# A change to a kernel

A Trainium2 kernel in raw Bass. Each change is traced through the code before it is run; then its result is given, and at the end why.

## The inputs

From the reference program:

~~~python
D_MODEL = 1024
BATCH = 1
SEQ = 256
DEPTH = 2
N_HEADS = 16
HEAD_DIM = D_MODEL // N_HEADS
D_FF = ((8 * D_MODEL // 3 + 127) // 128) * 128
CONV_WIDTH = 3
CHUNK = 64
Q_BLOCK = 128
N_A_LAYERS = DEPTH // 2
N_B_LAYERS = DEPTH - N_A_LAYERS
RMS_EPS = 1e-6
FORGET_BIAS = 3.0
N_MIXERS = 2
N_ATTN_LAYERS = (DEPTH + 1) // 2
N_REC_LAYERS = DEPTH // 2
HEAD_DIM_2 = 64
N_HEADS_2 = D_MODEL // HEAD_DIM_2
N_KV_HEADS = 2
GROUP = N_HEADS_2 // N_KV_HEADS
ATTN_WIDTH = N_HEADS_2 * HEAD_DIM_2
KV_WIDTH = N_KV_HEADS * HEAD_DIM_2
ATTN_IN = 2 * ATTN_WIDTH + 2 * KV_WIDTH
WINDOW = 128
ATTN_BLOCK = 128
ROPE_THETA = 500000.0
ROPE_DIM = HEAD_DIM_2 // 4
REC_HEADS = 8
REC_KEY_DIM = 128
REC_VALUE_DIM = D_MODEL // REC_HEADS
FORGET_DIM = REC_HEADS * REC_KEY_DIM
REC_WIDTH = REC_HEADS * REC_VALUE_DIM
REC_IN = 2 * FORGET_DIM + 2 * REC_WIDTH
REC_CHUNK = 32
NORM_EPS = 1e-6
_drawn_inputs = setup_inputs
def setup_inputs(seed=0):
    out = dict(first_inputs(seed))
    for name, value in second_inputs(seed + 1).items():
        if name != "x":
            out[name + "_2"] = value
    return out
def setup_inputs(seed=0):
    import zlib
    import numpy as np
    out = dict(_drawn_inputs(seed))
    spreads = {}
    factors = {'pre_norm_w_2': 3.141,
     'post_norm_w_2': 4.831,
     'attn_sinks_2': 5.254,
     'rec_lb_logits_2': 2.802,
     'rec_gnorm_w_2': 27.207,
     'attn_b_out_2': 8.0}
    for name, (base, spread) in spreads.items():
        noise = np.random.default_rng([zlib.crc32(name.encode()), seed]).standard_normal(out[name].shape)
        drawn = base * np.exp(spread * noise) if base else spread * noise
        out[name] = __import__('jax').numpy.asarray(drawn.astype(out[name].dtype))
    for name, factor in factors.items():
        out[name] = (out[name] * factor).astype(out[name].dtype)
    return out
~~~

## The kernel

This version passes the check below. Parts that the changes do not touch are left out, as marked.

~~~python
from contextlib import ExitStack
import numpy as np
import concourse.bass as bass
from concourse import mybir
F32 = mybir.dt.float32
F32R = mybir.dt.float32r
BF16 = mybir.dt.bfloat16
I32 = mybir.dt.int32
I8 = mybir.dt.int8
ALU = mybir.AluOpType
ACT = mybir.ActivationFunctionType
AX = mybir.AxisListType
P = 128
D = 1024
T = 256
TT = T // P
KT = D // P
H = 16
DH = D // H
FF = 2816
NJ = FF // 256
# ... lines 22 to 28 left out
UNIT = 2048
RAW = 3
HL = 3
EARLY = 1
# ... lines 33 to 53 left out
PV = {}
_c = 0
for _name, _n in [("sb_pre", 8), ("kv", 8), ("fox_pre", 8), ("ffn_pre0", 8), ("ffn_pre1", 8), ("at_pre", 8),
                  ("rec_pre", 8), ("bz", 8), ("lb0", 8), ("lb1", 8), ("conv", 2 * 22 * 2 * 4)]:
# ... lines 58 to 64 stand in the diff
        def sem(name):
            return ctx.enter_context(nc.semaphore(name))
        raw = sb("raw", [P, RAW, UNIT])
        w_hi = sb("w_hi", [P, HL, UNIT], F32R)
        w_lo = sb("w_lo", [P, HL, UNIT], F32R)
        xT = sb("xT", [P, KT, 2, T], F32R)
        xT_hi, xT_lo = xT[:, :, 0, :], xT[:, :, 1, :]
# ... lines 72 to 81 left out
        ident = sb("ident", [P, P])
# ... lines 83 to 107 left out
        rsum = sb("rsum", [P, 2, H, 2])
        lbv = sb("lbv", [P, 5, KT])
        rst = sb("rst", [P, 6, TT * REC_H])
        psC = ctx.enter_context(nc.psum_tensor("psC", [P, 4, 512], F32))
# ... lines 112 to 119 stand in the diff
        half_lo = sem("half_lo")
        tiles_lo = sem("tiles_lo")
        chunk_lo = sem("chunk_lo")
        first_x = sem("first_x")
# ... lines 124 to 126 left out
        hi_done = sem("hi_done")
# ... lines 128 to 177 left out
        block = ctx.enter_context(nc.Block())
        def region(at, n):
            return arena[:, at:at + n]
        def heads2(ap):
# ... lines 182 to 188 stand in the diff
        def up_bank(e, a):
            return (2 * (e % 2) + 2 + a) % 4
        st_khi, st_klo = ([heads2(o[:, :, :].rearrange("p k t -> p (k t)")[:, 5 * T:8 * T])] * 6
                          + [heads2(x[:, 768 * i:768 * i + 768]) for i in range(2)] for o, x in zip((oT_hi, oT_lo), flat))
        wf_sb = region(4608, KT * H).rearrange("p (k n) -> p k n", k=KT)
        wf_hi, wf_lo = (wf_r[:, i, :].rearrange("p (k n) -> p k n", k=KT) for i in range(2))
        ftmp = arena[0:H, 9984:10752].rearrange("p (i t) -> p i t", t=T)
        f_bias = region(3840, 384 * H).rearrange("p (h n) -> p h n", h=H)
        f_rows = nc.dram_tensor("f_rows", (H, T), F32, kind="Internal").ap()
        cv = region(0, 2048).rearrange("p (b g a t) -> p b g a t", b=2, g=2, a=2)
        ge = region(2048, 1024).rearrange("p (b n) -> p b n", b=2)
        gf = region(3072, 512)
        xs = region(3584, 1024).rearrange("p (g a t) -> p g a t", g=2, a=2)
        x_low = region(9344, 1024).rearrange("p (g a t) -> p g a t", g=2, a=2)
        qk_tok = region(2304, 2304).rearrange("p (t w) -> p t w", t=TT)
        kdup = region(4608, 512).rearrange("p (t g r d) -> p t g r d", t=TT, g=2, r=2)
        rtmp = region(5120, 1152).rearrange("p (i n d) -> p i n d", i=4, d=ROPE_HALF)
        bin_bc = region(6272, 1280)
# ... lines 207 to 209 left out
        gate_th = region(10112, 512).rearrange("p (a t) -> p a t", a=2)
        gated_t = region(10624, 512).rearrange("p (b n) -> p b n", b=2)
        half_bz = region(11136, KT)
        neg_sink = region(11144, H)
        keep_f = region(0, 2048)
        kk = region(2048, 2048)
        X = [region(4096, 2048), region(6144, 2048)]
        sc_diag = region(8192, 2048)
        sc_cross = region(10240, 1024)
# ... lines 219 to 225 left out
        cross_banks = psD[:, 2:4, :]
# ... lines 227 to 230 left out
        def window_out(p):
            return psD[:, 2 * (p % 2):2 * (p % 2) + 2, 384:512]
        def group_out(w, g):
            return psD[:, 0, :] if g == 3 else psC[:, ((3, 1, 2), (1, 3, 2))[w][g], :]
# ... lines 235 to 244 left out
        def col(name, i=0, n=1):
            return pv[:, PV[name] + i:PV[name] + i + n]
        def bank(e, b):
            return psC[:, 2 * (e % 2) + b, :]
        def unit_hi(u):
            return w_hi[:, u % HL, :]
        def unit_lo(u):
            return w_lo[:, u % HL, :]
# ... lines 253 to 262 left out
        def o_bank(i, tt, c):
            if i in (0, 2, 4):
                return psC[:, 2 * tt + 1 - c, :]
            return psD[:, 2 * tt + c, :]
        def xpart(n, b):
            if n % 2:
                return psD[:, b, :]
            return psC[:, 2 * ((E_FIRST[n] + 1) % 2) + b, :] if b < 2 else psD[:, b - 2, :]
        PLACE = [(1, 0), (2, 0), (0, 0), (0, 1), (3, 0), (3, 1), (2, 1), (1, 1)]
        def xtile(n, k):
            b, i = PLACE[k] if n % 2 else (k // 2, k % 2)
            return xpart(n, b)[:, i * T:i * T + T]
        def kv_tile(k, tt):
            return (xpart(4, tt) if k < 4 else psD[:, tt, :])[:, P * (k % 4):P * (k % 4) + P]
        def bank_turned(n, k):
            last = (0, 1, 3, 3, 5, 5, 6, 7)[k] if n % 2 else k | 1
            return KT * TT * (n - 1) + KT + last + 1
        def spread_bank(n):
            return psD[:, 0 if n % 2 else 3, 0:T]
# ... lines 282 to 286 left out
            return ap.rearrange("p (b two m) -> p b two m", two=2, m=m)
        def bc(ap2, n):
            return ap2.unsqueeze(2).to_broadcast([ap2.shape[0], ap2.shape[1], n])
        PRE = {"sb": 0, "ffn0": 1, "fox": 2, "ffn1": 3, "at": 4, "rec": 5}
# ... lines 291 to 300 stand in the diff
            sp.dma_start(raw[:, 2, :], stream[2]).then_inc(raw_loaded[2], 16)
            sp.dma_start(pos_i[:, :], pos).then_inc(pos_loaded, 16)
            def load(u, slot):
                sp.wait_ge(lo_done, u - RAW + 1)
                sp.dma_start(raw[:, slot, :], stream[u]).then_inc(raw_loaded[slot], 16)
            whole = NU // RAW
            with sp.Fori(1, whole) as i:
# ... lines 308 to 311 left out
            for tt in range(TT):
                for c in range(2):
                    if (tt, c) == (1, 1):
                        sp.wait_ge(last_rows_new, 1)
                        sp.dma_start(out[0, P:2 * P, 512:768], h[:, 1, 512:768]).then_inc(stored, 16)
                    sp.wait_ge(h_new, 2 * TT * 5 + 2 * tt + c + 1)
                    cols = slice(768 if (tt, c) == (1, 1) else 512 * c, 512 * c + 512)
                    sp.dma_start(out[0, tt * P:tt * P + P, cols], h[:, tt, cols]).then_inc(stored, 16)
            sp.wait_ge(stored, 16 * (2 * TT + 1))
        @block.gpsimd
        def _(pool):
            nc.gpsimd.memset(ident[:, :], 0.0).then_inc(pool_step, 1)
            pool.wait_ge(pool_step, 1)
            nc.gpsimd.affine_select(out=ident[:, :], in_=ident[:, :], compare_op=ALU.not_equal, fill=1.0, base=0,
# ... lines 326 to 377 left out
            for dst, src in ((wf_sb, wf), (bf_sb[:, :], bf), (sink_bc[:, :], sinks.partition_broadcast(P)), (gn_bc[:, :], gnorm.partition_broadcast(P))):
                pool.dma_start(dst, src).then_inc(small_loaded, 16)
            pool.dma_start(gbc[:, :], post_g[0].partition_broadcast(P)).then_inc(gbc_loaded, 16)
            pool.dma_start(pv[:, PV["conv"]:NPV], pvec[:, PV["conv"]:NPV]).then_inc(conv_loaded, 16)
            def next_gain(i):
                pool.wait_ge(h_new, 2 * TT * i)
                pool.dma_start(gbc[:, :], post_g[i].partition_broadcast(P)).then_inc(gbc_loaded, 16)
# ... lines 385 to 395 left out
            def forget_bias():
# ... lines 397 to 399 left out
                for g in range(4):
                    heads_ = slice(4 * g, 4 * g + 4)
                    pool.dma_start(f_bias[:, heads_, P:384], f_rows[heads_, :].partition_broadcast(P)).then_inc(forget_spread[g], 16)
                for g in range(4):
                    heads_ = slice(4 * g, 4 * g + 4)
# ... lines 405 to 408 left out
            for i in range(1, 4):
# ... lines 410 to 413 left out
                if i == 3:
                    pool.dma_start(bin_bc, b_in.partition_broadcast(P)).then_inc(bias_loaded, 16)
                    pool.dma_start(bout_row, b_out.partition_broadcast(33)).then_inc(bias_loaded, 16)
# ... lines 417 to 423 left out
            for tt in range(TT):
                r = slice(tt * REC_H, tt * REC_H + REC_H)
# ... lines 426 to 430 left out
        def _(act):
# ... lines 432 to 437 left out
            def split_hi(u, slot, raw_slot, loads, peeled):
# ... lines 439 to 441 left out
                nc.scalar.activation(w_hi[:, slot, :], raw[:, raw_slot, :], ACT.Copy).then_inc(hi_done, 1)
# ... lines 443 to 446 left out
            def split_quarter(u, q):
                cols = slice(512 * q, 512 * q + 512)
# ... lines 449 to 452 left out
                ins = nc.scalar.activation(w_hi[:, u % HL, cols], raw[:, u % RAW, cols], ACT.Copy)
                if q == 3:
                    ins.then_inc(hi_done, 1)
                    nsplit[0] = u + 1
            def split_half(u, i):
                cols = slice(1024 * i, 1024 * i + 1024)
# ... lines 459 to 461 left out
                    act.wait_ge(unit_done, u - HL + 1)
                nc.scalar.activation(w_hi[:, u % HL, cols], raw[:, u % RAW, cols], ACT.Copy).then_inc(hi_done if i else half_hi, 1)
                if i:
# ... lines 465 to 476 stand in the diff
                                     accum_out=st[:, n, c, tt:tt + 1]).then_inc(norm_ss, 1)
            def junk(tt, c):
# ... lines 479 to 492 stand in the diff
                        pre_square(n, 0, 1)
                    if n in SECOND and b in (1, 2):
                        pre_square(n, 1, b - 1)
                    for k in (2 * b, 2 * b + 1):
                        act.wait_ge(xT_turned, bank_turned(n, k))
                        rows = slice(P if n % 2 and k == 0 else 0, T)
                        ins = nc.scalar.activation((oT_hi if n == 2 else xT_hi)[:, k, rows], xtile(n, k)[:, rows], ACT.Copy,
                                                   scale=col(gain, k))
# ... lines 501 to 505 left out
            def pre_square(n, tt, c):
# ... lines 507 to 510 left out
                nc.scalar.activation(junk(tt, c), h[:, tt, 512 * c:512 * c + 512], ACT.Square, scale=D ** -0.5,
# ... lines 512 to 515 left out
            def first_tile_early(n, gain):
                act.wait_ge(xT_turned, KT * TT * (n - 1) + KT)
                nc.scalar.activation(xT_hi[:, 0, 0:P], xtile(n, 0)[:, 0:P], ACT.Copy, scale=col(gain, 0)).then_inc(early_x, 1)
                pre_square(n, 0, 0)
            def kv_x(tt):
                for k in range(KT):
                    if k % 4 == 0:
                        act.wait_ge(xT_turned, KT * TT * 3 + KT * tt + k + 4)
                    ins = nc.scalar.activation(xT_hi[:, k, tt * P:tt * P + P], kv_tile(k, tt), ACT.Copy, scale=col("at_pre", k))
                    if tt == 0:
                        ins.then_inc(kv_rows_hi, 1)
                    elif k == 0:
                        ins.then_inc(first_x, 1)
                    elif k % 2:
                        ins.then_inc(xT_hi_done, 1)
            def keys_x(b):
                act.wait_ge(xT_lo_done, xt_base(2) + b + 1)
                for k in (2 * b, 2 * b + 1):
                    ins = nc.scalar.activation(xT_hi[:, k, :], xpart(2, b)[:, (k % 2) * T:(k % 2) * T + T], ACT.Copy, scale=col("kv", k))
# ... lines 535 to 541 left out
            def evac(name, c, dst, n):
                chunk_wait(name, c)
                act.wait_ge(row_scale, TT * n + 2)
                nc.scalar.activation(dst, bank(E0[name] + c, 1), ACT.Copy, scale=st[:, 2 * n, 4, 1:2]).then_inc(chunk_freed_s, 1)
            def rec_values(c):
                chunk_wait("rec_i", c)
                act.wait_ge(row_scale, TT * 5 + 2)
                for tt in range(TT):
                    ins = nc.scalar.activation(vt[:, tt, 512 * c:512 * c + 512], bank(E0["rec_i"] + c, tt), ACT.Copy,
                                               scale=st[:, 10, 4, tt:tt + 1])
                ins.then_inc(chunk_freed_s, 1)
            def conv_ffn(layer):
# ... lines 554 to 557 left out
                def centre(j, par):
                    for g in range(2):
                        act.wait_ge(f["scaled"], 2 * j + g + 1)
                        for a in range(2):
                            at = PV["conv"] + layer * 176 + (2 * j + a) * 8 + g * 4
                            ins = nc.scalar.activation(cv[:, par, g, a, :], xs[:, g, a, :], ACT.Identity,
                                                       scale=pv[:, bass.ds(at + 2, 1)], bias=pv[:, bass.ds(at + 3, 1)])
                        ins.then_inc(f["centre"], 1)
                def lower(j, up_done):
                    for g in range(2):
# ... lines 568 to 572 left out
                        nc.scalar.activation(x_low[:, g], psC[:, at:at + 2, T:2 * T], ACT.Copy).then_inc(f["lower"], 1)
# ... lines 574 to 577 left out
                def gate_hi(j, par, peeled):
# ... lines 579 to 581 left out
                    nc.scalar.activation(gT_hi[:, par].rearrange("p a t -> p (a t)"), gf, ACT.Copy).then_inc(f["g_hi"], 1)
# ... lines 583 to 602 left out
                with act.Fori(0, (NJ - 5) // 2) as i:
                    for par in range(2):
                        j = 2 * i + (3 + par)
                        def split(k):
                            first = u0 + 3 * (3 + par) + k
# ... lines 608 to 618 left out
            def stick():
# ... lines 620 to 629 left out
                def probs(p):
# ... lines 631 to 633 left out
                    nc.scalar.activation(st_prob[p % 2], psD[:, 2 * (p % 2):2 * (p % 2) + 2, 0:384], ACT.Exp).then_inc(s["exp"], 1)
                def out_hi(g):
                    act.wait_ge(s["out"], g + 1)
                    nc.scalar.activation(oT_hi[:, 2 * g:2 * g + 2, :].rearrange("p k t -> p (k t)"), group_out(0, g), ACT.Copy).then_inc(s["ohi"], 1)
# ... lines 638 to 672 left out
            def probs_turned(w, p):
# ... lines 674 to 677 left out
                nc.scalar.activation(pair_pT[w][p % 2], psD[:, 2 * (p % 2):2 * (p % 2) + 2, 0:384], ACT.Copy).then_inc(s["pT"], 1)
            def fox():
                s = sm[0]
                u0 = U0["fox_k0"]
                def out_hi(g):
                    act.wait_ge(s["out"], g + 1)
                    nc.scalar.activation(oT_hi[:, 2 * g:2 * g + 2, :].rearrange("p k t -> p (k t)"), group_out(1, g), ACT.Copy).then_inc(s["ohi"], 1)
# ... lines 685 to 705 left out
            def window():
                s = sm[1]
                u0 = U0["at_z"]
                def gate_tanh(i):
# ... lines 710 to 712 left out
                    for a in range(2):
                        nc.scalar.activation(gate_th[:, a, :], zT[:, 2 * i + a, :], ACT.Tanh, bias=half_bz[:, 2 * i + a:2 * i + a + 1],
                                             scale=0.5)
# ... lines 716 to 719 left out
                def out_hi(p):
                    act.wait_ge(s["gated"], p + 1)
                    nc.scalar.activation(oT_hi[:, p, :], gated_t[:, p % 2, :], ACT.Copy).then_inc(s["ohi"], 1)
# ... lines 723 to 766 left out
            act.dma_start(pv[:, 0:PV["conv"]], pvec[:, 0:PV["conv"]]).then_inc(pv_loaded, 16)
# ... lines 768 to 775 left out
            nc.scalar.activation(neg_tri_r[:, :], neg_tri[:, :], ACT.Copy).then_inc(consts_act, 1)
            act.wait_ge(ones_made, 1)
            nc.scalar.activation(neg_ones_r[:, :], neg_ones[:, :], ACT.Copy).then_inc(consts_act, 1)
# ... lines 779 to 789 left out
            nc.scalar.activation(wf_hi, wf_sb, ACT.Copy).then_inc(consts_act, 1)
# ... lines 791 to 822 left out
            nc.scalar.activation(bout, bout_row, ACT.Copy, scale=-1.0).then_inc(bias_split, 1)
# ... lines 824 to 833 left out
            nc.scalar.activation(lbv[:, 2, :], lbv[:, 0, :], ACT.Sigmoid, scale=-1.0).then_inc(rec["bounds"], 1)
            def sigmoids(c):
# ... lines 836 to 838 left out
                nc.scalar.activation(kk[:, half], LV[:, half], ACT.Sigmoid, scale=-1.0).then_inc(rec["sigmoid"], 1)
# ... lines 840 to 857 left out
            def copy_blocks(n):
# ... lines 859 to 861 left out
                if m < 64:
                    for at in range(0, P, 2 * m):
                        local = at % 64 // 2
                        src = psD[at:at + m, level_bank(n), :].rearrange("p (g t) -> p g t", t=32)[:, :, local:local + m]
                        ins = nc.scalar.activation(tiles[at:at + m, :, at + m:at + 2 * m], src, ACT.Copy)
                else:
                    for h in range(2):
                        src = psD[64 * h:64 * h + 64, 0, :].rearrange("p (g t) -> p g t", t=m)
                        ins = nc.scalar.activation(tiles[0:64, 8 * h:8 * h + 8, 64:P], src, ACT.Copy)
# ... lines 871 to 881 left out
            nc.scalar.activation(sc_cross, cross_banks.rearrange("p b n -> p (b n)"), ACT.Copy).then_inc(rec["crossed"], 1)
            def out_squares(tt):
                act.wait_ge(rec["o"], tt + 1)
                for b in range(2):
                    at = tt * D + 512 * b
                    nc.scalar.activation(X[0][:, at:at + 512], psD[:, 2 * tt + b, :], ACT.Square).then_inc(rec["osq"], 1)
            def out_hi(b):
                for tt in range(TT):
                    act.wait_ge(rec["turned"], 2 * b + tt + 1)
                    nc.scalar.activation(oT_hi[:, 4 * b:4 * b + 4, tt * P:tt * P + P], blocks4(turned_bank(tt, b)),
                                         ACT.Copy).then_inc(rec["ohi"], 1)
# ... lines 893 to 905 left out
        def _(dve):
# ... lines 907 to 912 left out
            def magnitude(dst, src):
                return V.tensor_scalar(dst.bitcast(I32), src.bitcast(I32), 0x7FFFFFFF, None, ALU.bitwise_and)
            nsplit = [0]
            def split_lo(u, slot, raw_slot):
                dve.wait_ge(hi_done, u + 1)
                V.tensor_tensor(w_lo[:, slot, :], raw[:, raw_slot, :], w_hi[:, slot, :].bitcast(F32),
# ... lines 919 to 923 left out
            def split_quarter(u, q):
                cols = slice(512 * q, 512 * q + 512)
                if q == 0:
                    assert u == nsplit[0]
                    dve.wait_ge(hi_done, u + 1)
                ins = V.tensor_tensor(w_lo[:, u % HL, cols], raw[:, u % RAW, cols], w_hi[:, u % HL, cols].bitcast(F32), ALU.subtract)
# ... lines 930 to 932 left out
            def split_half(u, i):
                cols = slice(1024 * i, 1024 * i + 1024)
                if i:
                    dve.wait_ge(hi_done, u + 1)
# ... lines 937 to 939 left out
                V.tensor_tensor(w_lo[:, u % HL, cols], raw[:, u % RAW, cols], w_hi[:, u % HL, cols].bitcast(F32),
# ... lines 941 to 943 left out
            def split_chunk(u, c):
                dve.wait_ge(hi_done, u + 1)
                part = [a[:, b, :].rearrange("p (k n) -> p k n", k=2)[:, :, 512 * c:512 * c + 512]
                        for a, b in ((w_lo, u % HL), (raw, u % RAW), (w_hi, u % HL))]
                V.tensor_tensor(part[0], part[1], part[2].bitcast(F32), ALU.subtract).then_inc(lo_done if c else chunk_lo, 1)
                nsplit[0] = u + 1
            def split_tiles(u, i):
                cols = slice(1024 * i, 1024 * i + 1024)
                dve.wait_ge(hi_done, u + 1)
                V.tensor_tensor(w_lo[:, u % HL, cols], raw[:, u % RAW, cols], w_hi[:, u % HL, cols].bitcast(F32),
                                ALU.subtract).then_inc(lo_done if i else tiles_lo, 1)
                nsplit[0] = u + 1
            def early_quarter(u, q):
                cols = slice(512 * q, 512 * q + 512)
                if q == 3:
# ... lines 959 to 965 stand in the diff
                at = slice(tt, tt + 1)
                dve.wait_ge(norm_ss, squares(n, tt, 0))
                V.tensor_scalar(st[:, n, 2, at], st[:, n, 0, at], EPS, None, ALU.add).then_inc(norm_half, 1)
            def row_mean(n, tt):
                at = slice(tt, tt + 1)
                dve.wait_ge(norm_ss, squares(n, tt, 1))
# ... lines 972 to 982 stand in the diff
            def pre(n, gain):
                for b in range(4):
                    if n in SECOND and b == 2:
                        pre_means(n)
                    dve.wait_ge(xT_hi_done, xt_base(n) + b + 1)
                    for k in (2 * b, 2 * b + 1):
                        hi, lo = (oT_hi, oT_lo) if n == 2 else (xT_hi, xT_lo)
                        ins = V.scalar_tensor_tensor(lo[:, k, :], xtile(n, k), col(gain, k),
# ... lines 991 to 994 left out
            def kv_x_lo(tt, ks):
                for k in ks:
                    if tt == 0 and k % 4 == 0:
                        dve.wait_ge(kv_rows_hi, k + 4)
                    elif tt and k % 4 == 0:
                        dve.wait_ge(xT_hi_done, xt_base(4) + k // 2 + 2)
                    rows = slice(tt * P, tt * P + P)
                    ins = V.scalar_tensor_tensor(xT_lo[:, k, rows], kv_tile(k, tt), col("at_pre", k), xT_hi[:, k, rows].bitcast(F32),
# ... lines 1003 to 1005 left out
                    elif k % 2:
# ... lines 1007 to 1011 left out
            def pre_diagonals(n):
# ... lines 1013 to 1015 left out
                for tt in range(TT):
                    V.tensor_scalar(scale_diag[:, tt * P:tt * P + P], ident[:, :], st[:, 2 * n, 4, tt:tt + 1], None,
# ... lines 1018 to 1021 left out
            def post(i):
                n = 2 * i + 1
                dve.wait_ge(gbc_loaded, 16 * (i + 1))
                def gain(tt, c):
                    cols = slice(512 * c, 512 * c + 512)
                    dve.wait_ge(norm_ss, squares(n, tt, c))
                    V.tensor_tensor(hn[:, tt, cols], o_bank(i, tt, c), gbc[:, cols], ALU.mult).then_inc(norm_gain, 1)
                def update(tt, c):
                    cols = slice(512 * c, 512 * c + 512)
                    dve.wait_ge(norm_gain, 2 * TT * i + 2 * tt + c + 1)
                    dve.wait_ge(norm_scale, TT * i + tt + 1)
                    V.scalar_tensor_tensor(h[:, tt, cols], hn[:, tt, cols], st[:, n, 4, tt:tt + 1], h[:, tt, cols], ALU.mult,
# ... lines 1034 to 1047 left out
                if i < 5:
                    dve.wait_ge(norm_gain, 2 * TT * i + 3)
                    dve.wait_ge(norm_scale, TT * i + 2)
                    first = 256 if i % 2 else P
                    for cols, signal in ((slice(0, first), first_rows), (slice(first, 512), h_new)):
                        V.scalar_tensor_tensor(h[:, 1, cols], hn[:, 1, cols], st[:, n, 4, 1:2], h[:, 1, cols], ALU.mult,
# ... lines 1054 to 1071 left out
            def evac_features(name, c, dst, scale=None, signal=None, first=0):
                chunk_wait(name, c)
                for b in range(2):
                    k = 4 * (c - first) + 2 * b
                    src, out_ = along(bank(E0[name] + c, b)), dst[:, k:k + 2, :]
                    if scale is None:
                        ins = V.tensor_tensor(out_, src, row_bc, ALU.mult)
                    else:
                        ins = V.scalar_tensor_tensor(out_, src, scale, row_bc, ALU.mult, ALU.mult)
# ... lines 1081 to 1086 left out
            def conv_ffn(layer):
# ... lines 1088 to 1143 left out
                with dve.Fori(0, (NJ - 5) // 2) as i:
                    for par in range(2):
                        j = 2 * i + (3 + par)
                        def split(k):
                            first = u0 + 3 * (3 + par) + k
# ... lines 1149 to 1159 left out
            def stick():
# ... lines 1161 to 1169 left out
                def keep(p):
                    dve.wait_ge(s["ln"], p + 1)
                    part = st_soft[p % 2]
                    V.scalar_tensor_tensor(part, psD[:, 2 * (p % 2):2 * (p % 2) + 2, 0:384], 0.0, part, ALU.max, ALU.add).then_inc(s["kept"], 1)
# ... lines 1174 to 1310 left out
            def copy_turned():
# ... lines 1312 to 1314 left out
                V.tensor_copy(kT[:, 0:2, :].rearrange("p k t -> p (k t)"), psD[:, 2, :]).then_inc(rope["copied"], 1)
# ... lines 1316 to 1501 left out
            V.tensor_tensor(lbv[:, 0, :], col("lb1", 0, 8), col("lb0", 0, 8), ALU.subtract).then_inc(rec["bound"], 1)
# ... lines 1503 to 1591 left out
            def out_mean(tt):
                r = slice(tt * REC_H, tt * REC_H + REC_H)
# ... lines 1594 to 1600 left out
            def out_scaled(tt):
                dve.wait_ge(rec["oscale"], tt + 1)
                for b in range(2):
                    at = tt * REC_H + 4 * b
                    V.tensor_tensor(blocks4(X[1][:, tt * D + 512 * b:tt * D + 512 * b + 512]), blocks4(psD[:, 2 * tt + b, :]),
                                    rst[:, 2, at:at + 4].unsqueeze(2).to_broadcast([P, 4, P]), ALU.mult).then_inc(rec["scaled"], 1)
            def out_gated(b):
                dve.wait_ge(rec["gate"], b + 1)
                dve.wait_ge(rec["scaled"], 2 * TT)
                for tt in range(TT):
                    at = slice(tt * D + 512 * b, tt * D + 512 * b + 512)
# ... lines 1612 to 1636 left out
        def _(pe):
# ... lines 1638 to 1642 left out
            def stay_warm(out, count, constant):
                for _ in range(count):
                    MM(out, constant[:, :], constant[:, :], start=True, stop=True, skip_group_check=True)
            def transposes(n, tt, ks):
                for k in ks:
# ... lines 1648 to 1651 left out
                    elif k in ((0, 4), (1 if n % 2 else 2, 4))[tt]:
                        pe.wait_ge(h_new, 2 * (TT * (n - 1) + tt) + k // 4 + 1)
                    tile = kv_tile(k, tt) if n == 4 else xtile(n, k)[:, tt * P:tt * P + P]
                    nc.tensor.transpose(tile, h[:, tt, k * P:k * P + P], ident[:, :]).then_inc(xT_turned, 1)
# ... lines 1656 to 1662 stand in the diff
                    return
                stay_warm(xpart(n, 3)[:, T + P:2 * T], 10, neg_tri_r)
                transposes(n, 1, range(4))
            def spread_scales(n):
# ... lines 1667 to 1683 left out
            def features_half(u, uslot, e, half, xt):
                hi = w_hi[:, uslot, :].rearrange("p (k n) -> p k n", k=4)
                lo = w_lo[:, uslot, :].rearrange("p (k n) -> p k n", k=4)
# ... lines 1687 to 1695 left out
            def up_wide(u, uslot, half, e, half_done, banks_free):
                hi = w_hi[:, uslot, :].rearrange("p (k n) -> p k n", k=4)
                lo = w_lo[:, uslot, :].rearrange("p (k n) -> p k n", k=4)
# ... lines 1699 to 1770 left out
            def narrow_first(u, e, xt, n):
                hi, lo = (a(u).rearrange("p (k n) -> p k n", k=KT) for a in (unit_hi, unit_lo))
                def rounded(tt, ks):
                    out, rows = bank(e, tt)[:, 0:256], slice(tt * P, tt * P + P)
# ... lines 1775 to 1781 left out
                def remainders(tt, ks):
                    out, rows = bank(e, tt)[:, 0:256], slice(tt * P, tt * P + P)
# ... lines 1784 to 1802 left out
            def tokens_rounded_first(u, outs, half, xt):
                hi, lo = (a(u).rearrange("p (k n) -> p k n", k=4) for a in (unit_hi, unit_lo))
                pe.wait_ge(hi_done, u + 1)
                for tt in range(TT):
                    rows = slice(tt * P, tt * P + P)
# ... lines 1808 to 1812 left out
                for tt in range(TT):
                    rows = slice(tt * P, tt * P + P)
# ... lines 1815 to 1824 left out
            def quartered(u, e, xt):
                hi, lo = (a(u).rearrange("p (k n) -> p k n", k=KT) for a in (unit_hi, unit_lo))
                outs_ = [bank(e, 0)[:, a * T:a * T + T] for a in range(2)]
                def weights_lo(b):
                    if b < 3:
                        pe.wait_ge(quarter_lo, 3 * u + b + 1)
                    else:
                        pe.wait_ge(lo_done, u + 1)
                def weights_hi(b):
                    if b < 3:
                        pe.wait_ge(quarter_hi, 3 * u + b + 1)
                    else:
                        pe.wait_ge(hi_done, u + 1)
                def rounded(b):
                    weights_hi(b)
                    for k in (2 * b, 2 * b + 1):
                        if u == 0:
                            x_k_wait(0, k)
# ... lines 1843 to 1862 left out
            def conv_ffn(layer):
                f, u0, e0 = ffn[layer], U0[f"ffn{layer}"], E0[f"ffn{layer}"]
                xt = (xT_hi, xT_lo)
                pre_n = 1 + 2 * layer
                def down_part(d, u, uslot, par, tt, c, first=False, last=False):
                    hi = w_hi[:, uslot, :].rearrange("p (k n) -> p k n", k=2)
                    lo = w_lo[:, uslot, :].rearrange("p (k n) -> p k n", k=2)
# ... lines 1870 to 1874 left out
                    for k in range(2):
                        ins = product3(psD[:, 2 * tt + c, :],
                                       (gT_hi[:, par, k, tt * P:tt * P + P], gT_lo[:, par, k, tt * P:tt * P + P]),
                                       (hi[:, k, 512 * c:512 * c + 512], lo[:, k, 512 * c:512 * c + 512]),
                                       start=(first and k == 0), stop=(last and k == 1))
                    return ins
                def down(d, u, uslot, par, first):
                    for tt in range(TT):
                        for c in range(2):
                            ins = down_part(d, u, uslot, par, tt, c, first)
# ... lines 1885 to 1901 left out
                with pe.Fori(0, (NJ - 5) // 2) as i:
                    for par in range(2):
                        j0 = 3 + par
                        first = u0 + 3 * j0 - 1
                        for half in range(2):
                            up_wide(first + half + 6 * i, (first + half) % HL, half, e0, f["upper"], banks_free(2 * i + j0))
                        down(2 * i + (j0 - 1), first + 2 + 6 * i, (first + 2) % HL, (j0 - 1) % 2, False)
# ... lines 1909 to 1923 left out
            def features_piece(e, u, part):
# ... lines 1925 to 1930 left out
                for k in range(4 * half, 4 * half + 4):
                    ins = product3(out, (hi[:, k, a * P:a * P + P], lo[:, k, a * P:a * P + P]), (xT_hi[:, k, :], xT_lo[:, k, :]),
# ... lines 1933 to 1935 left out
            def values_piece(e, u0, part):
# ... lines 1937 to 1943 left out
                rows = slice(tt * P, tt * P + P)
# ... lines 1945 to 1970 left out
            def turn_probs(w, p):
                s = sm[w]
                pe.wait_ge(s["norm"], p + 1)
                for r in range(2):
                    for b in range(3):
                        cols = slice(P * b, P * b + P)
# ... lines 1977 to 1985 left out
            def stick():
# ... lines 1987 to 2011 left out
                def outs_group(g):
                    pe.wait_ge(s["prob"], 2 * g + 2)
                    pe.wait_ge(chunk_freed_s, S_FREED[E0[f"sb_v{g // 2}"]])
                    for i in range(2):
                        p, cols = 2 * g + i, group_out(0, g)[:, i * T:i * T + T]
                        o = [cols[DH * r:DH * r + DH] for r in range(2)]
                        first = [(2 * p + r) * DH for r in range(2)]
# ... lines 2019 to 2028 left out
                def first_rounded(e, u):
                    wait_banks(e)
                    pe.wait_ge(hi_done, u + 1)
# ... lines 2032 to 2104 left out
            def fox():
# ... lines 2106 to 2124 left out
                def outs_group(g):
                    pe.wait_ge(s["pT"], 2 * g + 2)
                    pe.wait_ge(chunk_freed_s, S_FREED[E0[f"fox_v{g // 2}"]])
                    for i in range(2):
                        p, cols = 2 * g + i, group_out(1, g)[:, i * T:i * T + T]
                        o = [cols[DH * r:DH * r + DH] for r in range(2)]
                        first = [(2 * p + r) * DH for r in range(2)]
# ... lines 2132 to 2355 left out
            def outputs(tt):
# ... lines 2357 to 2360 left out
                for g in range(REC_H):
                    o = psD[:, 2 * tt + g // 4, P * (g % 4):P * (g % 4) + P]
# ... lines 2363 to 2369 left out
            def turn_outputs(b):
                pe.wait_ge(chunk_freed_v, V_FREED[E0["rec_z"] + b])
                pe.wait_ge(chunk_freed_s, S_FREED[E0["rec_z"] + b])
                for tt in range(TT):
                    pe.wait_ge(rec["gated"], 2 * b + tt + 1)
                    for k in range(4):
                        ins = nc.tensor.transpose(turned_bank(tt, b)[:, P * k:P * k + P],
                                                  X[1][:, tt * D + 512 * b + k * P:tt * D + 512 * b + k * P + P], ident[:, :])
# ... lines 2378 to 2416 left out
def whole_loads(u):
    return u // RAW + (u % RAW >= EARLY)
def xt_base(n):
    return 4 * n
def column_units(w):
    n = w.shape[1] // 512
    return np.ascontiguousarray(w.reshape(2, 4, P, n, 512).transpose(3, 0, 2, 1, 4)).reshape(2 * n, P, UNIT)
def narrow_units(w):
    n = w.shape[1] // 256
    return np.ascontiguousarray(w.reshape(KT, P, n, 256).transpose(2, 1, 0, 3)).reshape(n, P, UNIT)
def ffn_units(up, down):
    cols = np.stack([up[:, :FF].reshape(D, NJ, 256), up[:, FF:].reshape(D, NJ, 256)], axis=2)
    ups = column_units(cols.reshape(D, NJ * 512)).reshape(NJ, 2, P, UNIT)
    downs = down.reshape(NJ, 2, P, D).transpose(0, 2, 1, 3).reshape(NJ, P, UNIT)
# ... lines 2431 to 2434 left out
    return np.stack(order)
def per_partition(v):
    return v.reshape(-1, P).T
def kernel(**a):
    import concourse.bacc as bacc
    from concourse.bass_utils import run_bass_kernel_spmd
    a = {k: np.asarray(v) for k, v in a.items()}
# ... lines 2442 to 2444 left out
    sb_qk = np.stack([narrow_units(w_sb[:, D * i:D * i + D]) for i in range(2)], axis=1).reshape(2, 4, P, UNIT)
    sb_v = column_units(w_sb[:, 2 * D:]).reshape(2, 2, P, UNIT)
    sb_qkv = np.concatenate([sb_qk, sb_v], axis=1).reshape(12, P, UNIT)
    fox_kv = np.concatenate([narrow_units(w_kvf[:, :D]).reshape(2, 2, P, UNIT),
                             column_units(w_kvf[:, D:2 * D]).reshape(2, 2, P, UNIT)], axis=1).reshape(8, P, UNIT)
    stream = np.concatenate([
# ... lines 2451 to 2456 left out
    conv = np.concatenate([a["conv_w"], a["conv_b"][:, None, :]], axis=1)
    conv = conv.reshape(2, 4, 2, FF // P, P).transpose(4, 0, 3, 2, 1).reshape(P, -1)
    pvec = np.concatenate([
        per_partition(a["sb_pre_g"][0]), per_partition(a["kv_norm_g"]), per_partition(a["fox_pre_g"][0]),
        per_partition(a["ffn_pre_g"][0]), per_partition(a["ffn_pre_g"][1]), per_partition(a["pre_norm_w_2"][0]),
        per_partition(a["pre_norm_w_2"][1]), per_partition(a["attn_b_in_2"][0][D + 256:]),
# ... lines 2463 to 2471 stand in the diff
    arrays = {k: np.ascontiguousarray(v) for k, v in arrays.items()}
    nc = bacc.Bacc("TRN2", target_bir_lowering=False, num_devices=1)
    args = [nc.dram_tensor(k, v.shape, mybir.dt.from_np(v.dtype), kind="ExternalInput").ap() for k, v in arrays.items()]
    out = nc.dram_tensor("out", (1, T, D), F32, kind="ExternalOutput").ap()
    build(nc, *args, out)
    r = run_bass_kernel_spmd(nc, [arrays], core_ids=[0])
    return r.results[0]["out"]
~~~

## The check

Each version is built for the chip and then run in the instruction-level simulator with its race detector on. The run must end, and the outputs must be finite and agree with the reference within bounds. A version can fail by a data race, a semaphore race, a deadlock, NaN or inf, wrong values, a read of memory that it has not written, or a refusal by the build. The simulator fills memory that was never written with NaN and refuses most reads of bytes that still belong to an earlier tile.

## Change 1, to the kernel above

~~~diff
--- before.py
+++ after.py
@@ -58,7 +58,7 @@
     PV[_name] = _c
     _c += _n
 NPV = _c
-def build(nc, stream, x_feat, pvec, post_g, x_in, wf, bf, b_in, b_out, sinks, gnorm, pos, out):
+def build(nc, stream, first, pvec, post_g, x_in, wf, bf, b_in, b_out, sinks, gnorm, pos, out):
     with ExitStack() as ctx:
         def sb(name, shape, dt=F32):
             return ctx.enter_context(nc.sbuf_tensor(name, shape, dt))
@@ -112,8 +112,7 @@
         psD = ctx.enter_context(nc.psum_tensor("psD", [P, 4, 512], F32))
         psD_rows = psD[:, :, :].rearrange("p (t b) n -> p t (b n)", t=TT)
         raw_loaded = [sem(f"raw_loaded{i}") for i in range(RAW)]
-        feat_loaded = [sem(f"feat_loaded{i}") for i in range(2)]
-        early_loaded = [sem(f"early_loaded{i}") for i in range(2)]
+        early_loaded = [sem(f"early_loaded{q}") for q in range(4)]
         quarter_hi = sem("quarter_hi")
         quarter_lo = sem("quarter_lo")
         half_hi = sem("half_hi")
@@ -182,7 +181,7 @@
             return ap.rearrange("p (h n) -> p h n", h=2)
         st_soft = [heads2(region(768 * i, 768)) for i in range(2)]
         st_prob = [heads2(region(1536 + 768 * i, 768)) for i in range(2)]
-        xq = region(6144, KT * T).rearrange("p (k t) -> p k t", k=KT)
+        early = region(6144, 4096).rearrange("p (q n) -> p q n", q=4)
         pair_p = [region(768 * i, 768).rearrange("p (h n) -> p h n", h=2) for i in range(3)]
         pair_pT = [[region(at + 768 * i, 768).rearrange("p (h n) -> p h n", h=2) for i in range(2)] for at in (2304, 8576)]
         flat = [xT[:, 4 * i:4 * i + 4].rearrange("p k i t -> p (k i t)") for i in range(2)]
@@ -291,10 +290,8 @@
         LEVELS = [1, 2, 4, 8, 16, 32, 64]
         @block.sync
         def _(sp):
-            for i in range(2):
-                cols = slice(1024 * i, 1024 * i + 1024)
-                sp.dma_start(xq[:, 4 * i:4 * i + 4, :], x_feat[:, 4 * i:4 * i + 4, :]).then_inc(feat_loaded[i], 16)
-                sp.dma_start(raw[:, 0, cols], stream[0, :, cols]).then_inc(early_loaded[i], 16)
+            for q in range(4):
+                sp.dma_start(early[:, q, :], first[q]).then_inc(early_loaded[q], 16)
             sp.dma_start(raw[:, 1, :], stream[1]).then_inc(raw_loaded[1], 16)
             for tt in range(TT):
                 sp.dma_start(h[:, tt, :], x_in[0, tt * P:tt * P + P, :]).then_inc(x_loaded[tt], 16)
@@ -465,12 +462,10 @@
                     nsplit[0] = u + 1
             def early_quarter(u, q):
                 cols = slice(512 * q, 512 * q + 512)
-                if u < EARLY:
-                    if q % 2 == 0:
-                        act.wait_ge(early_loaded[q // 2], 16)
-                elif q == 0:
+                if u and q == 0:
                     act.wait_ge(raw_loaded[u], 16)
-                nc.scalar.activation(w_hi[:, u, cols], raw[:, u, cols], ACT.Copy).then_inc(hi_done if q == 3 else quarter_hi, 1)
+                src = raw[:, u, cols] if u else early[:, q, 512:1024]
+                nc.scalar.activation(w_hi[:, u, cols], src, ACT.Copy).then_inc(hi_done if q == 3 else quarter_hi, 1)
                 nsplit[0] = u + 1
             def mean_square(n, tt, c, src, junk):
                 nc.scalar.activation(junk, src, ACT.Square, scale=D ** -0.5,
@@ -479,14 +474,15 @@
                 return kT[:, 4 * tt:4 * tt + 4, :].rearrange("p k t -> p (k t)")[:, 512 * c:512 * c + 512]
             def first_pre():
                 for b in range(4):
-                    if b % 2 == 0:
-                        act.wait_ge(feat_loaded[b // 2], 16)
-                    for k in (2 * b, 2 * b + 1):
-                        ins = nc.scalar.activation(xT_hi[:, k, :], xq[:, k, :], ACT.Copy, scale=col("sb_pre", k))
+                    act.wait_ge(early_loaded[b], 16)
+                    for i in range(2):
+                        k = 2 * b + i
+                        ins = nc.scalar.activation(xT_hi[:, k, :], early[:, b, T * i:T * i + T], ACT.Copy, scale=col("sb_pre", k))
                         if k == 0:
                             ins.then_inc(first_x, 1)
                     ins.then_inc(xT_hi_done, 1)
-                    early_quarter(0, b)
+                    if b:
+                        early_quarter(0, b)
             def pre(n, gain):
                 for b in range(4):
                     if n % 2 and b == 1:
@@ -959,7 +955,8 @@
                     dve.wait_ge(hi_done, u + 1)
                 else:
                     dve.wait_ge(quarter_hi, 3 * u + q + 1)
-                V.tensor_tensor(w_lo[:, u, cols], raw[:, u, cols], w_hi[:, u, cols].bitcast(F32),
+                src = raw[:, u, cols] if u else early[:, q, 512:1024]
+                V.tensor_tensor(w_lo[:, u, cols], src, w_hi[:, u, cols].bitcast(F32),
                                 ALU.subtract).then_inc(lo_done if q == 3 else quarter_lo, 1)
                 nsplit[0] = u + 1
             def half_mean(n, tt):
@@ -972,11 +969,13 @@
                 dve.wait_ge(norm_half, TT * (n // 2) + tt + 1)
                 V.tensor_tensor(st[:, n, 3, at], st[:, n, 1, at], st[:, n, 2, at], ALU.add).then_inc(norm_mean, 1)
             def first_pre():
+                dve.wait_ge(early_loaded[0], 16)
+                V.tensor_copy(w_hi[:, 0, 0:512], early[:, 0, 512:1024]).then_inc(quarter_hi, 1)
                 for b in range(4):
                     dve.wait_ge(xT_hi_done, b + 1)
                     for i in range(2):
                         k = 2 * b + i
-                        ins = V.scalar_tensor_tensor(xT_lo[:, k, :], xq[:, k, :], col("sb_pre", k),
+                        ins = V.scalar_tensor_tensor(xT_lo[:, k, :], early[:, b, T * i:T * i + T], col("sb_pre", k),
                                                      xT_hi[:, k, :].bitcast(F32), ALU.mult, ALU.subtract)
                     ins.then_inc(xT_lo_done, 1)
                     early_quarter(0, b)
@@ -1656,7 +1655,7 @@
             def turn(n):
                 if n == 0:
                     pe.wait_ge(ident_made, 1)
-                    stay_warm(psD[:, 3, 0:P], 15, ident)
+                    stay_warm(psD[:, 3, 0:P], 12, ident)
                     return
                 transposes(n, 0, range(KT))
                 if n == 4:
@@ -2463,9 +2462,10 @@
         per_partition(a["rec_lb_logits_2"][0]), per_partition(a["rec_lb_logits_2"][1]), conv], axis=1)
     post_g = np.stack([a["sb_post_g"][0], a["ffn_post_g"][0], a["fox_post_g"][0], a["ffn_post_g"][1],
                        a["post_norm_w_2"][0], a["post_norm_w_2"][1]])
-    x_feat = np.ascontiguousarray(a["x"][0].T.reshape(KT, P, T).transpose(1, 0, 2))
+    x_feat = a["x"][0].T.reshape(4, 2, P, T).transpose(0, 2, 1, 3).reshape(4, P, 2 * T)
+    first = np.concatenate([x_feat, stream[0].reshape(P, 4, 512).transpose(1, 0, 2)], axis=2)
     arrays = {
-        "stream": stream, "x_feat": x_feat, "pvec": pvec, "post_g": post_g, "x_in": a["x"],
+        "stream": stream, "first": first, "pvec": pvec, "post_g": post_g, "x_in": a["x"],
         "wf": w_kvf[:, 2 * D:].reshape(KT, P, H).transpose(1, 0, 2), "bf": a["b_f"].reshape(H, 1),
         "b_in": a["attn_b_in_2"][0][:D + 256], "b_out": a["attn_b_out_2"][0], "sinks": a["attn_sinks_2"][0],
         "gnorm": a["rec_gnorm_w_2"][0], "pos": a["positions_2"].reshape(TT, P).T}
~~~

### Trace

1. The diff, hunk by hunk.
   - `build` takes `first` in place of `x_feat`.
   - `feat_loaded[2]` goes, and `early_loaded` grows from 2 to 4 semaphores.
   - `xq` (arena 6144 to 8192) becomes `early` (6144 to 10240, four blocks of 1024).
   - The sync queue loads `early[:, q, :]` from `first[q]` four times and no longer fills `raw[:, 0, :]`.
   - ACT `early_quarter` takes its unit 0 source from `early[:, q, 512:1024]`.
   - ACT `first_pre` waits per block and skips `early_quarter(0, 0)`.
   - DVE `early_quarter` changes its source in the same way.
   - DVE `first_pre` starts with a copy into `w_hi[:, 0, 0:512]` that increments `quarter_hi`, then reads x from `early`.
   - PE `stay_warm` runs 12 matmuls instead of 15.
   - The host builds `first`.

2. Host layout. `a["x"][0].T` is 1024 × 256. Reshaped to (4, 2, 128, 256) and transposed it gives block b, partition, i, t, so feature tile k = 2b + i sits at columns 256i. The weights `stream[0].reshape(P, 4, 512).transpose(1, 0, 2)` put quarter q at columns 512 to 1024. Shapes (4, 128, 512) and (4, 128, 512) join to (4, 128, 1024), which matches `early[:, q, :]`. The readers index `T * i:T * i + T` and `512:1024`, so values agree.

3. Does the larger arena region collide with an early writer? The new columns are 8192 to 10240. The printed names over them are `x_low` (9344), `ftmp` (9984), the second `pair_pT` (8576) and `sc_diag`, which belong to the feed-forward, fox and recurrent phases. `wf_sb` is 4608 to 4736, clear of `early`. The lines for some regions are left out, so only the printed ones are covered. `f_bias` starts at 3840 with 6144 columns and ends at 9984, but `forget_bias` belongs to the fox phase.

4. Is `raw` slot 0 still consistent? Unit 0 no longer touches it. `load(3, 0)` follows `sp.wait_ge(lo_done, u - RAW + 1)`, which is 1 for u = 3, and `whole_loads` counts slot 0 loads from unit 3 on, as `u % RAW >= EARLY` adds nothing for slot 0. The count matches `raw_loaded[0]`, whose first increment is still unit 3.

5. The waits on loads. ACT block b waits `early_loaded[b]` at 16, one DMA per semaphore, and 16 is the full increment that the Trainium skill's DMA page says means all data landed. `early_quarter(0, b)` for b = 1, 2, 3 follows that same wait in ACT's program. DVE waits `early_loaded[0]` itself before its copy; for later b its reads follow `dve.wait_ge(xT_hi_done, b + 1)`, incremented by ACT after its own wait on block b. The lost `feat_loaded` waits are covered.

6. Is the new operand legal? `V.tensor_copy(w_hi[:, 0, 0:512], early[:, 0, 512:1024])` is fp32 SBUF into an F32R SBUF tile, 128 partitions, 512 columns on both sides. DVE already writes F32R into `w_lo`. The quarter is the right one, columns 0 to 512 of unit 0.

7. Now `quarter_hi`. Before, all its unit 0 increments came from ACT: q = 0, 1, 2 in order, so value b + 1 meant quarters 0 to b were done. After the change the increments are:
   - DVE: `V.tensor_copy(w_hi[:, 0, 0:512], ...).then_inc(quarter_hi, 1)`;
   - ACT: `early_quarter(0, 1)` and `early_quarter(0, 2)`, one each.
   The total is still 3, and q = 3 still goes to `hi_done`. So later thresholds `3 * u + q + 1` for other units still count correctly.

8. Which increment meets each wait? PE's `weights_hi(0)` is `pe.wait_ge(quarter_hi, 3 * u + b + 1)`, that is 1. DVE's `early_quarter(0, 0)` also waits for 1. Value 1 can come from DVE's copy or from ACT's quarter 1. Value 2, for quarter 1, can be DVE plus ACT quarter 1, or ACT quarters 1 and 2 with the copy outstanding. Among unit 0's own increments, only value 3 pins all three.

9. Does a line order ACT's quarter 1 after DVE's copy? ACT's path is wait `early_loaded[0]`, two copies for k = 0 and 1, `xT_hi_done`, wait `early_loaded[1]`, two copies, then `early_quarter(0, 1)`. The full body of that function is in the diff, and for u = 0 it has no wait. Nothing in ACT's `first_pre` waits on DVE. In the other direction, DVE's copy precedes its `xT_hi_done` waits, but those make DVE follow ACT, not ACT follow DVE. The increments on the two engines are therefore unordered; the Trainium skill's architecture page says engines run in parallel and synchronise only through semaphores.

10. Could timing or a later wait close it? In a usual run the copy finishes before ACT's fourth activation, so value 1 would come from DVE. That is a duration, not an order. On PE, `rounded(0)` begins with `weights_hi(0)`, and the printed x wait `x_k_wait(0, k)` comes after it; its body is left out. If it waits on ACT's x work such as `first_x`, it still says nothing of DVE's copy. If ACT gets ahead, PE reads `w_hi[:, 0, 0:512]` before the copy has written it, so the ambiguity is a real hazard.

11. The remaining places. `stay_warm(psD[:, 3, 0:P], 12, ident)` only issues fewer matmuls into the same bank. `early_quarter` for u = 1 still reads `raw[:, u, cols]` after `raw_loaded[u]`. No cycle appears: DVE's new wait depends only on a DMA.

12. Weighing. Layout, loads, space and slot reuse hold on the printed lines. The one fault is the shared `quarter_hi`: its wait for 1 on PE and DVE, and its wait for 2, can be met by increments of two unordered engines. Values and progress would likely be right on the usual timing, so the forecast is that the race detector reports the semaphore first, with the data race on `w_hi` as its consequence.

Verdict before the run: it fails with a semaphore race (chance of passing: 14 in 100).

### Result

The version failed with a semaphore race.

~~~text
SemaphoreRace: Activation (I-320) increments semaphore 107:quarter_hi from 1 to 2 and is not ordered after PE (I-3668)'s wait for it >= 1, which can be met by DVE (I-1750) (incremented it to 1) and also by this update: on hardware the wait may pass after either.
~~~

## Trying a fix

Step 9 found it: Activation I-320's increment of `quarter_hi` from 1 to 2 is ordered neither after PE I-3668's wait for 1 nor after DVE I-1750's increment to 1. ACT must wait for that increment before its first one, keeping the count at 3.

~~~diff
--- before.py
+++ after.py
@@ -482,4 +482,6 @@
                             ins.then_inc(first_x, 1)
                     ins.then_inc(xT_hi_done, 1)
+                    if b == 1:
+                        act.wait_ge(quarter_hi, 1)
                     if b:
                         early_quarter(0, b)
~~~

Only DVE's copy can now raise `quarter_hi` to 1, and ACT's two increments follow it, so values 1, 2 and 3 mean quarters 0, 0 to 1 and 0 to 2. Thresholds for later units stay. DVE's copy needs only `early_loaded[0]` on the printed lines, so no cycle is seen. The remaining risk is a hidden conflict over arena columns 8192 to 10240, or a left-out line before DVE's copy, which seems small. Chance of passing: 88 in 100.

The patched version passed the check.

The run confirms, in the simulator and not on a chip, that one wait on ACT removes the semaphore race with no cycle or other fault. It cures the fault and keeps DVE's copy. It gives up one overlap: `early_quarter(0, 1)` now waits for that copy, though it writes other columns. That the arena risk was small rested on left-out lines.

## Why change 1 failed

The rule: for a wait for at least a count, an increment that the wait did not count, but that could help meet it in place of one that it counted, must be ordered after the wait, or after the increments that the wait counted. ACT's increment was ordered after neither. Before change 1 ACT alone made these increments, in program order.

On a chip, engines synchronise only through semaphores, as the Trainium skill's architecture page states. If ACT got ahead, PE would read `w_hi[:, 0, 0:512]` before the copy lands; that timing was not run.

The trace in hindsight. Steps 7 to 9 decided it: two producers, a wait for 1 that either can meet, and no line that makes ACT follow DVE.

Step 3 is false in its list: "The printed names over them are" leaves out `gate_th`, `region(10112, 512)`, which covers 10112 to 10624 and so overlaps `early` up to 10240. It belongs to the window phase, which step 3's list of phases omits. So does the second `pair_pT`, by its index: `turn_probs` pairs `w` with `sm[w]`, `window` uses `sm[1]`, and `fox` uses `sm[0]`. The patched version keeps the same `early` region, so the result settles that doubt for the simulator.

Step 10's "the copy finishes before ACT's fourth activation" is a guess at timing; `early_quarter(0, 1)` is the fifth activation in `first_pre`. Step 3 and the `x_k_wait` remark in step 10 rested on left-out lines. The data race that step 12 names as a consequence was not reported.

To carry over. When one piece of a counted sequence moves to another engine, check every wait on the shared semaphore for whether increments of the two engines can arrive in either order; an unchanged total does not make an intermediate value mean the same piece.
